# A change to a kernel

A Trainium2 kernel in raw Bass. Each change is traced through the code before it is run; then its result is given, and at the end why.

## The inputs

From the reference program:

~~~python
D_MODEL = 2048
BATCH = 1
SEQ = 256
DEPTH = 1
CHUNK = 64
N_MEM = 256
FOX_HEADS = 16
FOX_HEAD_DIM = 128
FOX_WIDTH = FOX_HEADS * FOX_HEAD_DIM
CONV_WIDTH = 2048
CONV_TAPS = 3
MEM_HEADS = 4
MEM_HEAD_DIM = 128
MEM_WIDTH = MEM_HEADS * MEM_HEAD_DIM
D_FF = 5632
Q_BLOCK = 128
N_BRANCH = 2
EPS = 1e-6
FORGET_BIAS_INIT = 3.0
W_IN_COLS = 3 * FOX_WIDTH + FOX_HEADS + 3 * CONV_WIDTH + N_BRANCH * D_MODEL
kernel_name = "hybrid_fox_shortconv_macaron_sandwich"
_drawn_inputs = setup_inputs
def setup_inputs(seed: int = 0) -> dict:
    key = jax.random.key(seed)
    ks = jax.random.split(key, 32)
    f32 = jnp.float32
    def w(k, shape, fan_in):
        return jax.random.normal(k, shape, f32) * (fan_in ** -0.5)
    def gain(k, shape):
        return 1.0 + 0.05 * jax.random.normal(k, shape, f32)
    L, D = DEPTH, D_MODEL
    return {
        "x": jax.random.normal(ks[0], (BATCH, SEQ, D), f32),
        "mem": jax.random.normal(ks[1], (BATCH, N_MEM, D), f32),
        "ffn1_pre_g": gain(ks[2], (L, D)),
        "ffn1_w13": w(ks[3], (L, D, 2 * D_FF), D),
        "ffn1_w2": w(ks[4], (L, D_FF, D), D_FF),
        "ffn1_post_g": gain(ks[5], (L, D)),
        "mix_pre_g": gain(ks[6], (L, D)),
        "w_in": w(ks[7], (L, D, W_IN_COLS), D),
        "forget_bias": FORGET_BIAS_INIT + 0.1 * jax.random.normal(ks[8], (L, FOX_HEADS), f32),
        "gate_bias": 0.02 * jax.random.normal(ks[9], (L, N_BRANCH, D), f32),
        "conv_w": w(ks[10], (L, CONV_TAPS, CONV_WIDTH), CONV_TAPS),
        "conv_b": 0.02 * jax.random.normal(ks[11], (L, CONV_WIDTH), f32),
        "w_out": w(ks[12], (L, D, D), D),
        "mix_post_g": gain(ks[13], (L, D)),
        "mem_q_pre_g": gain(ks[14], (L, D)),
        "mem_kv_g": gain(ks[15], (L, D)),
        "w_mq": w(ks[16], (L, D, MEM_WIDTH), D),
        "w_mkv": w(ks[17], (L, D, 2 * MEM_WIDTH), D),
        "w_mo": w(ks[18], (L, MEM_WIDTH, D), MEM_WIDTH),
        "mem_post_g": gain(ks[19], (L, D)),
        "ffn2_pre_g": gain(ks[20], (L, D)),
        "ffn2_w13": w(ks[21], (L, D, 2 * D_FF), D),
        "ffn2_w2": w(ks[22], (L, D_FF, D), D_FF),
        "ffn2_post_g": gain(ks[23], (L, D)),
    }
def setup_inputs(seed=0):
    import zlib
    import numpy as np
    out = dict(_drawn_inputs(seed))
    spreads = {}
    factors = {'forget_bias': 42.408,
     'gate_bias': 8.0,
     'conv_b': 4.39,
     'ffn2_pre_g': 2.999,
     'ffn2_post_g': 4.321}
    for name, (base, spread) in spreads.items():
        noise = np.random.default_rng([zlib.crc32(name.encode()), seed]).standard_normal(out[name].shape)
        drawn = base * np.exp(spread * noise) if base else spread * noise
        out[name] = __import__('jax').numpy.asarray(drawn.astype(out[name].dtype))
    for name, factor in factors.items():
        out[name] = (out[name] * factor).astype(out[name].dtype)
    return out
~~~

## The kernel

This version passes the check below. Parts that the changes do not touch are left out, as marked.

~~~python
from contextlib import ExitStack
import concourse.bass as bass
from concourse import mybir
P = 128
T = 256
D = 2048
KD = D // P
DFF = 5632
KF = DFF // P
H = 16
MH = 4
SCALE = float(P) ** -0.5
EPS = 1e-6
NEG = -1e30
UK = 2
GT = 4
# ... lines 17 to 23 left out
G1 = DFF // 256
U1 = KD // UK
G2 = D // (GT * P)
U2 = KF // UK
PAIRS = H // 2
UM = 4 * U1
UO = MH // UK
F1A, F1A_G = 0, 0
F1B, F1B_G = F1A + G1 * U1, F1A_G + G1
MIX, MIX_G = F1B + G2 * U2, F1B_G + G2
MIX1, MIX1_G = MIX + UM + 2, MIX_G + 5
WO, WO_G = MIX1 + (PAIRS - 1) * UM, MIX1_G + (PAIRS - 1) * 4
MKV, MKV_G = WO + G2 * U1, WO_G + G2
MQ, MQ_G = MKV + 2 * U1, MKV_G + 2
MO, MO_G = MQ + U1, MQ_G + 1
F2A, F2A_G = MO + G2 * UO, MO_G + G2
# ... lines 40 to 46 stand in the diff
        ends.append(n)
    return ends
# ... lines 49 to 54 stand in the diff
PAR_ROWS = (P, NPAR - P)
B_NORM, B_S, B_PT, B_Y = 4, 5, 6, 7
B_SCORE = (B_S, B_NORM)
class Chain:
    def __init__(self, eng, sem):
        self.eng, self.sem, self.n, self.loop = eng, sem, 0, None
    def step(self, ins):
        self.n += 1
        ins.then_inc(self.sem, 1)
# ... lines 64 to 75 left out
def build(nc, a, out):
    with ExitStack() as ctx:
        def sem(name):
            return ctx.enter_context(nc.semaphore(name))
        at = [(nc.sbuf_base + 63) // 32 * 32]
        def place(name, shape, dt=F32, offset=None):
            size = 4
            for n in shape[1:]:
                size *= n
            size = (size + 31) // 32 * 32
            if offset is None:
                offset, at[0] = at[0], at[0] + size
            return nc.alloc_sbuf_tensor_at(name, shape, dt, offset=offset)
        h = place("h", [P, KD, T])
        xs_at = at[0]
        xs = place("xs", [P, KD, 2, T], F32R)
        f = place("f", [P, KD, T], offset=xs_at + KD * T * 4)
        raw = place("raw", [P, RING, UW])
        w_hi = place("w_hi", [P, RING, UW], F32R)
# ... lines 95 to 102 stand in the diff
        mask = place("mask", [P, P])
        par = place("par", [P, NPAR])
        prm = place("prm", [P, KD, 6])
        fbias = place("fbias", [H, 1])
        sq = place("sq", [P, 2, 2 * T])
        sqsum = place("sqsum", [P, 2 * T])
# ... lines 109 to 114 left out
        mrg = place("mrg", [P, KD, 2, T], F32R, arena)
# ... lines 116 to 135 left out
        fz = place("fz", [H, 8, T], F32, memr_at)
# ... lines 137 to 156 left out
        ps = ctx.enter_context(nc.psum_tensor("ps", [P, 8, 512], F32))
# ... lines 158 to 170 left out
        grp_out = sem("grp_out")
# ... lines 172 to 175 left out
        sq_ready = sem("sq_ready")
        sq_added = sem("sq_added")
# ... lines 178 to 183 stand in the diff
        dve_own = sem("dve_own")
        pool_own = sem("pool_own")
# ... lines 186 to 198 left out
        ncm_done = sem("ncm_done")
        z_ready = sem("z_ready")
        taps_done = sem("taps_done")
# ... lines 202 to 215 left out
        m_ready = sem("m_ready")
# ... lines 217 to 236 left out
        def slot_of(n):
            return n % RING
# ... lines 239 to 242 left out
        def _(sp):
# ... lines 244 to 246 left out
            def load(n0, src, per=0, i=None):
                n = n0
                if n >= RING:
                    sp.wait_ge(lo_done, of(n - RING + 1, per, i))
                s = slot_of(n)
                if len(src.shape) == 4:
                    dst = raw[:, s, :].rearrange("p (k s n) -> p k s n", k=src.shape[1], s=2)
                    halves = [(dst[:, :, b, :], src[:, :, b, :]) for b in range(2)]
                else:
                    dst = raw[:, s, :].rearrange("p (k n) -> p k n", k=src.shape[1])
                    mid = src.shape[1] // 2
                    halves = [(dst[:, :mid, :], src[:, :mid, :]), (dst[:, mid:, :], src[:, mid:, :])]
                for to, frm in halves:
                    sp.dma_start(to, frm).then_inc(landed[s], 16)
            def columns(w, u, c, width=GT * P):
                return w[:, UK * u:UK * u + UK, bass.ds(c, width)]
            def two_columns(w, u, c):
                return w[:, UK * u:UK * u + UK, :, bass.ds(c, 2 * P)]
            def ffn(w13, w2, n13, n2):
# ... lines 266 to 269 left out
                with sp.Fori(0, G1 - 1) as i:
                    for u in range(U1):
                        load(n13 + U1 + u, two_columns(w13, u, i * 256 + 256), U1, i)
                with sp.Fori(0, G2 // 2) as i:
                    for m in range(2):
                        for u in range(U2):
                            load(n2 + m * U2 + u, columns(w2, u, i * 1024 + m * 512), 2 * U2, i)
            ffn(a["ffn1_w13"], a["ffn1_w2"], F1A, F1B)
            w_in = a["w_in"].rearrange("o (k p) n -> p (o k) n", p=P)
            cx = 3 * D + H
# ... lines 280 to 289 stand in the diff
            sp.wait_ge(w_used, MIX1)
            sp.dma_start(memr[:, :, :], a["mem"].rearrange("o (b p) n -> p (o b) n", p=P)).then_inc(mem_landed, 16)
# ... lines 292 to 295 left out
            with sp.Fori(0, G2) as i:
                for u in range(U1):
                    load(WO + u, columns(w_out, u, i * 512), U1, i)
# ... lines 299 to 308 left out
        def _(act):
# ... lines 310 to 321 left out
            def unit(n0, per=0, i=None):
                s = slot_of(n0)
                act.wait_ge(landed[s], of(32 * (n0 // RING + 1), 32 * (per // RING), i))
                if n0 >= RING:
                    act.wait_ge(w_used, of(n0 - RING + 1, per, i))
                nc.scalar.copy(w_hi[:, s, :], raw[:, s, :]).then_inc(hi_done, 1)
            def units(n0, count):
# ... lines 329 to 335 left out
                for j in range(loops * RING, count):
# ... lines 337 to 344 stand in the diff
                for k in (2 * kp, 2 * kp + 1):
                    ins = nc.scalar.activation(xs[:, k, 0, :], h[:, k, :], ACT.Copy, scale=par[:, gain + k:gain + k + 1])
                ins.then_inc(xhi_ready, 1)
                square_pair(norm, kp, h[:, 2 * kp:2 * kp + 2, :])
            def input_and_units(base, norm, gain, n0):
                for kp in range(HP):
# ... lines 351 to 353 left out
            def branch_out(norm, grp, m):
                act.wait_ge(grp_out, grp + 1)
# ... lines 356 to 361 left out
            def ffn(k, base, norm, gain, n13, n2, grp2):
# ... lines 363 to 375 left out
                silu(k, G1 - 1)
                for m in range(G2):
                    units(n2 + m * U2 + RING, U2 if m < G2 - 1 else U2 - RING)
                    if m < G2 - 1:
# ... lines 380 to 383 left out
            for u in range(RING):
# ... lines 385 to 391 stand in the diff
                act.wait_ge(grp_out, p * 4 + MIX1_G)
# ... lines 393 to 403 left out
            def pair_params(i):
                if not isinstance(i, int) or i > 0:
                    act.wait_ge(taps_done, i)
                nc.scalar.copy(prp[:, :, :], prm[:, bass.ds(i * 2, 2), :]).then_inc(prm_set, 1)
# ... lines 408 to 420 stand in the diff
                    pair_params(0)
# ... lines 422 to 437 left out
            for j in range(G2 * U1):
                unit(WO + j)
                if j == 0:
                    pair_starts(PAIRS - 1)
                if j == 3:
                    gates(PAIRS - 1)
                if j == 4:
                    head_exp(PAIRS - 1, 0)
# ... lines 446 to 452 stand in the diff
                                             accum_out=mst[:, b:b + 1]).then_inc(msq_done, 1)
                for kp in range(HP):
# ... lines 455 to 497 left out
        def _(dve):
# ... lines 499 to 504 left out
            def unit(n0, per=0, i=None):
                s = slot_of(n0)
                dve.wait_ge(hi_done, of(n0 + 1, per, i))
                nc.vector.tensor_tensor(w_lo[:, s, :], raw[:, s, :], w_hi[:, s, :].bitcast(F32),
                                        ALU.subtract).then_inc(lo_done, 1)
# ... lines 510 to 518 left out
                    unit(n0 + j)
            def group_done(grp, per=0, i=None):
# ... lines 521 to 530 stand in the diff
                    ins = nc.vector.scalar_tensor_tensor(
                        out=xs[:, k, 1, :], in0=h[:, k, :], scalar=par[:, gain + k:gain + k + 1],
                        in1=xs[:, k, 0, :].bitcast(F32), op0=ALU.mult, op1=ALU.subtract)
                ins.then_inc(x_ready, 1)
            def input_and_units(base, gain, n0, update):
                update(0)
                for kp in range(HP):
                    if kp + 1 < HP:
# ... lines 539 to 542 left out
            def branch_tiles(grp, m):
                group_done(grp)
                nc.vector.tensor_copy(f[:, 4 * m:4 * m + 4, :], banks(grp)).then_inc(grp_out, 1)
            def branch_norm(gain, kp):
                for k in (2 * kp, 2 * kp + 1):
                    ins = nc.vector.scalar_tensor_tensor(
                        out=f[:, k, :], in0=f[:, k, :], scalar=par[:, gain + k:gain + k + 1],
                        in1=r_out[:, :], op0=ALU.mult, op1=ALU.mult)
                ins.then_inc(t_ready, 1)
# ... lines 552 to 558 stand in the diff
                nc.vector.tensor_tensor(up[:, :, :], banks(par_grp, 1, 1), tile_tokens(r_in, 2), ALU.mult).then_inc(grp_out, 1)
            def gate_times_up(k, grp, n, per=0, i=None):
                dve.wait_ge(silu_done, of(k * G1 + n + 1, per, i))
                dve.wait_ge(grp_out, of(grp + 1, per, i))
                own.step(nc.vector.tensor_tensor(up[:, :, :], gt[:, :, :], up[:, :, :], ALU.mult))
                own.settle()
                where = bass.ds(2 * n if i is None else i * (2 * per) + 2 * n, 2)
                own.step(nc.vector.tensor_copy(g[:, where, 0, :], up[:, :, :]))
# ... lines 567 to 569 left out
            def ffn(k, base, norm, gain, n13, grp13, n2, grp2, update):
                input_and_units(base, gain, n13, update)
                for j in range(U1, 2 * U1):
# ... lines 573 to 579 stand in the diff
                with dve.Fori(0, (G1 - 2) // 2) as i:
                    own.enter(i, 4)
# ... lines 582 to 588 left out
                own.leave((G1 - 2) // 2)
# ... lines 590 to 592 left out
                gate_times_up(k, grp2 - 1, G1 - 1)
                for m in range(G2):
                    units(n2 + m * U2 + RING, U2 if m < G2 - 1 else U2 - RING)
                    if m < G2 - 1:
# ... lines 597 to 602 stand in the diff
            own.settle()
            nc.vector.tensor_copy(prm[:, :, 0:4].rearrange("p k f -> p f k"),
                                  par[:, C_CW:NPAR].rearrange("p (f k) -> p f k", f=4))
            nc.vector.tensor_scalar(prm[:, :, 4:6].rearrange("p k f -> p f k"),
                                    par[:, C_GB:C_CW].rearrange("p (f k) -> p f k", f=2),
                                    -1.0, None, ALU.mult).then_inc(par_ready, 1)
# ... lines 609 to 620 left out
            def pair_qk(p, grp, par_grp, per=0, i=None):
                group_done(grp, per, i)
                nc.vector.tensor_tensor(qk[:, :, :], banks(par_grp), tile_tokens(r_in, 4), ALU.mult).then_inc(grp_out, 1)
            def pair_vc(p, grp, par_grp, per=0, i=None):
                group_done(grp, per, i)
                nc.vector.tensor_tensor(vc[:, :, :], banks(par_grp), tile_tokens(r_in, 4), ALU.mult).then_inc(grp_out, 1)
# ... lines 627 to 629 left out
            def pair_bc(p, grp, par_grp, per=0, i=None):
# ... lines 631 to 633 left out
                nc.vector.tensor_tensor(bc[:, :, :], banks(par_grp), tile_tokens(r_in, 4), ALU.mult).then_inc(grp_out, 1)
            def pair_taps(p):
# ... lines 636 to 641 left out
                for tap in (1, 2):
                    for t in range(2):
                        ins = nc.vector.scalar_tensor_tensor(out=yc[:, t, :], in0=zp[:, t, tap:tap + T], scalar=prp[:, t, tap:tap + 1],
# ... lines 645 to 648 left out
                ins.then_inc(taps_done, 1)
            def pair_gates(p, grp, par_grp, per=0, i=None):
                group_done(grp, per, i)
                nc.vector.tensor_tensor(gat[:, :, :], banks(par_grp), tile_tokens(r_in, 4), ALU.mult)                    .then_inc(grp_out, 1)
# ... lines 653 to 657 left out
            def pair_decay(p):
                dve.wait_ge(ncr_landed, p * 16 + 16)
                dve.wait_ge(cq_set, p + 1)
                for hd in range(2):
# ... lines 662 to 664 left out
                    ins = nc.vector.scalar_tensor_tensor(out=ncm[:, hd, 2 * P:3 * P], in0=ncr[:, hd, P:T], scalar=cq[:, 1, hd:hd + 1],
                                                         in1=mask[:, :], op0=ALU.add, op1=ALU.add)
# ... lines 667 to 673 stand in the diff
                nc.vector.reduce_max(st[:, hd, 0:1], lg[:, hd, 0:P], AX_X)
                own.step(nc.vector.reduce_max(st[:, hd, 1:2], lg[:, hd, P:3 * P], AX_X))
                own.settle()
                nc.vector.tensor_scalar(st[:, hd, 0:2], st[:, hd, 0:2], -1.0, None, ALU.mult).then_inc(l_ready, 1)
            def head_probs(p, hd):
                dve.wait_ge(e_done, p * 2 + hd + 1)
                own.step(nc.vector.reciprocal(st[:, hd, 4:6], st[:, hd, 2:4]))
                own.settle()
                nc.vector.tensor_scalar(lg[:, hd, 0:P], lg[:, hd, 0:P], st[:, hd, 4:5], None, ALU.mult)
                nc.vector.tensor_scalar(lg[:, hd, P:3 * P], lg[:, hd, P:3 * P], st[:, hd, 5:6], None, ALU.mult).then_inc(p_ready, 1)
            def head_pt(p, hd):
                dve.wait_ge(pt_full, p * 2 + hd + 1)
                nc.vector.tensor_copy(pt[:, hd, :], ps[:, B_PT, 0:3 * P]).then_inc(pt_ready, 1)
# ... lines 687 to 693 stand in the diff
                own.step(nc.vector.tensor_tensor(mg[:, :], mg[:, :], yc[:, hd, :], ALU.add))
                own.settle()
                k = bass.ds(p * 2 + hd, 1)
                mgt = mg[:, :].rearrange("p (o t) -> p o t", o=1)
                own.step(nc.vector.tensor_copy(mrg[:, k, 0, :], mgt))
                own.settle()
                nc.vector.tensor_tensor(mrg[:, k, 1, :], mgt, mrg[:, k, 0, :].bitcast(F32), ALU.subtract).then_inc(m_ready, 1)
            for j in range(U1, UM + 2):
# ... lines 702 to 712 stand in the diff
                    own.settle()
                    own.step(nc.vector.tensor_scalar(fz[:, 1, :], fz[:, 0, :], -1.0, None, ALU.mult))
# ... lines 715 to 721 stand in the diff
                    nc.vector.scalar_tensor_tensor(out=fz[:, 6, :], in0=fz[:, 3, :], scalar=-1.0, in1=fz[:, 2, :],
# ... lines 723 to 743 stand in the diff
                if j == 31:
                    pair_taps(0)
            dve.wait_ge(taps_done, 1)
            with dve.Fori(0, PAIRS - 1) as i:
# ... lines 748 to 783 left out
            for j in range(G2 * U1):
# ... lines 785 to 804 left out
                if j == 13:
                    dve.wait_ge(msq_done, 2)
                    nc.vector.tensor_scalar(mst[:, 2:4], mst[:, 0:2], 1.0 / D, EPS, ALU.mult, ALU.add).then_inc(mm_ready, 1)
                if j == 14:
                    dve.wait_ge(mr_ready, 1)
                    for b in range(2):
                        nc.vector.tensor_scalar(memr[:, b, :], memr[:, b, :], mst[:, 4 + b:5 + b], None, ALU.mult).then_inc(memn_ready, 1)
                for kp in range(HP):
                    if j == min(18 + 2 * kp, 31):
                        dve.wait_ge(memhi_ready, kp + 1)
                        for t in range(2):
                            k = 2 * kp + t
                            ins = nc.vector.scalar_tensor_tensor(
# ... lines 818 to 824 left out
            branch_tiles(MKV_G - 1, G2 - 1)
            branch_scale(N_MIXOUT, MKV_G)
            input_and_units(2 * HP, C_MQPRE, MKV, lambda kp: branch_norm(C_MIXPOST, kp))
            for j in range(U1, 2 * U1):
                unit(MKV + j)
                if j == 11:
                    group_done(MKV_G)
# ... lines 832 to 837 stand in the diff
                    group_done(MKV_G + 1)
                    nc.vector.tensor_copy(vt[:, :, :], banks(MKV_G + 1)).then_inc(grp_out, 1)
                if j == 7:
                    dve.wait_ge(mvt_full, 1)
                    nc.vector.tensor_copy(mvtok[:, :, :, :].rearrange("p m b d -> p (m b d)"),
# ... lines 843 to 849 stand in the diff
                dve.wait_ge(ms_full, hd + 1)
                own.step(nc.vector.reduce_max(mmx[:, hd, 0:2], ps[:, 4 + hd, :].rearrange("p (b k) -> p b k", b=2), AX_X))
                own.settle()
                nc.vector.tensor_scalar(mmx[:, hd, 0:2], mmx[:, hd, 0:2], -SCALE, None, ALU.mult).then_inc(mmax_ready, 1)
            for hd in range(MH):
                dve.wait_ge(mexp_done, hd + 1)
                own.step(nc.vector.reciprocal(mmx[:, hd, 4:6], mmx[:, hd, 2:4]))
# ... lines 857 to 885 left out
        def _(pool):
# ... lines 887 to 897 left out
            def add_squares(norm, kp):
                c = norm * HP + kp
                pool.wait_ge(sq_ready, c + 1)
                if kp == 0:
                    if norm > 0:
# ... lines 903 to 921 stand in the diff
                for kp in range(HP):
                    if kp + 1 < HP:
# ... lines 924 to 928 left out
            for kp in range(HP):
                add_squares(N_F1, kp)
            inverse_rms(N_F1)
# ... lines 932 to 938 stand in the diff
            def pair_conv_gate(p):
                pool.wait_ge(sig_ready, p + 1)
                pool.wait_ge(ycb_done, p + 1)
                nc.gpsimd.tensor_tensor(yc[:, :, :], yc[:, :, :], gat[:, 2:4, :], ALU.mult).then_inc(ymix_ready, 1)
            own.step(nc.gpsimd.memset(zp[:, :, 0:2], 0.0))
            own.settle()
            pair_conv(0, lambda: pool.wait_ge(grp_out, MIX_G + 4))
            with pool.Fori(0, PAIRS - 1) as i:
                pair_conv_gate(i)
                pair_conv(i + 1, lambda: pool.wait_ge(grp_out, i * 4 + MIX1_G + 3))
            pair_conv_gate(PAIRS - 1)
            pool.wait_ge(mm_ready, 1)
            nc.gpsimd.tensor_tensor(mst[:, 4:6], mst[:, 2:4], mhalf[:, 0:2], ALU.pow).then_inc(mr_ready, 1)
# ... lines 952 to 955 left out
        def _(pe):
            def product(n0, grp, x, k0, first=False, last=False, ready=None, per=0, i=None, grp_per=0):
                s = slot_of(n0)
                pe.wait_ge(lo_done, of(n0 + 1, per, i))
                if ready is not None:
                    pe.wait_ge(*ready)
                if first and grp >= 2:
                    pe.wait_ge(grp_out, of(grp - 1, grp_per, i))
                for kk in range(UK):
                    for m in range(GT):
# ... lines 966 to 971 left out
                        ins = nc.tensor.matmul(o, lo, x[:, k0 + kk, 0, :], start=False,
                                               stop=last and kk == UK - 1, skip_group_check=True)
                return ins
            def unit(n0, grp, x, k0, units=U1, ready=None, per=0, i=None, grp_per=0):
                last = k0 == UK * (units - 1)
# ... lines 977 to 993 stand in the diff
                            unit(n13 + (2 + b) * U1 + u, grp13 + 2 + b, xs, UK * u, per=2 * U1, i=i, grp_per=2)
                with pe.Fori(0, G2 // 2) as i:
                    for b in range(2):
                        for u in range(U2):
# ... lines 998 to 1003 stand in the diff
            nc.tensor.transpose(ps[:, 1, 0:NPAR - P], prow[0:NPAR - P, 1, :], ident[0:NPAR - P, 0:NPAR - P]).then_inc(par_t, 1)
            for kp in range(HP):
# ... lines 1006 to 1038 left out
            def pair_values(p, grp_done):
                grp_done()
                for hd in range(2):
                    for b in range(2):
                        ins = nc.tensor.transpose(ps[:, B_Y, (hd * 2 + b) * P:(hd * 2 + b + 1) * P],
                                                  vc[:, hd, b * P:(b + 1) * P], ident[:, :])
                ins.then_inc(vt_full, 1)
# ... lines 1046 to 1057 stand in the diff
                        nc.tensor.matmul(o, hi, xs[:, k, 0, :], start=k == 0, stop=False, skip_group_check=True)
# ... lines 1059 to 1076 stand in the diff
                    nc.tensor.matmul(ps[:, B_PT, H:2 * H], tri1[:, 0:P], ftok[:, 1, :], start=False, stop=True)
# ... lines 1078 to 1085 stand in the diff
                    if j == 1:
                        head_scores(i, 0)
# ... lines 1088 to 1097 left out
                    if j == 19:
                        pe.wait_ge(y_out, i * 2 + 2)
                        pair_values(i + 1, lambda: pe.wait_ge(grp_out, i * 4 + MIX1_G + 2))
# ... lines 1101 to 1107 stand in the diff
                if j == 2:
                    head_transpose(last, 0)
# ... lines 1110 to 1114 left out
                for kp in range(HP):
                    if j == 13 + 2 * kp:
# ... lines 1117 to 1119 left out
                        for t in range(2):
                            for b in range(2):
                                k = 2 * kp + t
                                ins = nc.tensor.transpose(ps[:, 5 + kp % 2, (t * 2 + b) * P:(t * 2 + b + 1) * P],
                                                          memr[:, b, k * P:(k + 1) * P], ident[:, :])
                        ins.then_inc(memt_full, 1)
            for j in range(2 * U1):
                u = j % U1
# ... lines 1128 to 1135 stand in the diff
                    pe.wait_ge(grp_out, MKV_G + 2)
                    for hd in range(MH):
                        for b in range(2):
                            c = (hd % 2 * 2 + b) * P
                            ins = nc.tensor.transpose(ps[:, 5 + hd // 2, c:c + P], vt[:, hd, b * P:(b + 1) * P], ident[:, :])
                    ins.then_inc(mvt_full, 1)
            pe.wait_ge(mvtok_ready, 1)
            pe.wait_ge(grp_out, MQ_G + 1)
# ... lines 1144 to 1148 left out
            for hd in range(MH):
                pe.wait_ge(mp_ready, hd + 1)
                for kb in range(2):
                    for b in range(2):
                        ins = nc.tensor.transpose(ps[:, hd, (kb * 2 + b) * P:(kb * 2 + b + 1) * P],
                                                  ml[:, hd, b, kb * P:(kb + 1) * P], ident[:, :])
# ... lines 1155 to 1159 left out
                ins.then_inc(mo_full, 1)
            for j in range(G2 * UO):
# ... lines 1162 to 1167 stand in the diff
                pe.wait_ge(h_ready, 4 * HP + 2 * q + 2)
                for t in range(4):
                    ins = nc.tensor.transpose(ps[:, c, t * P:(t + 1) * P], h[:, 4 * q + t, b * P:(b + 1) * P], ident[:, :])
                ins.then_inc(ot_full, 1)
_INS = ["x", "mem", "ffn1_pre_g", "ffn1_w13", "ffn1_w2", "ffn1_post_g", "mix_pre_g", "w_in", "forget_bias",
# ... lines 1173 to 1186 left out
~~~

## The check

Each version is built for the chip and then run in the instruction-level simulator with its race detector on. The run must end, and the outputs must be finite and agree with the reference within bounds. A version can fail by a data race, a semaphore race, a deadlock, NaN or inf, wrong values, a read of memory that it has not written, or a refusal by the build. The simulator fills memory that was never written with NaN and refuses most reads of bytes that still belong to an earlier tile.

## Change 1, to the kernel above

~~~diff
--- before.py
+++ after.py
@@ -40,7 +40,7 @@
 F2B, F2B_G = F2A + G1 * U1, F2A_G + G1
 def group_ends():
     ends, n = [], 0
-    sizes = ([U1] * G1 + [U2] * G2 + [U1, 2, U1, U1, U1] + [U1] * 4 * (PAIRS - 1) + [U1] * G2
+    sizes = ([U1] * G1 + [U2] * G2 + [U1, U1, 2, U1, U1] + [U1] * 4 * (PAIRS - 1) + [U1] * G2
              + [U1] * 3 + [UO] * G2 + [U1] * G1 + [U2] * G2)
     for size in sizes:
         n += size
@@ -49,6 +49,8 @@
 ENDS = group_ends()
 N_F1, N_F1OUT, N_MIX, N_MIXOUT, N_MQ, N_MOUT, N_F2, N_F2OUT = range(8)
 HP = KD // 2
+def added(norm, kp):
+    return norm * HP - norm // 2 * 2 + kp
 (C_F1PRE, C_F1POST, C_MIXPRE, C_MIXPOST, C_MQPRE, C_MKV, C_MPOST, C_F2PRE,
  C_F2POST, C_GB, _C1, C_CW, _C2, _C3, C_CB) = range(0, 15 * KD, KD)
 NPAR = 15 * KD
@@ -95,8 +97,10 @@
         w_lo = place("w_lo", [P, RING, UW], F32R)
         r_in = place("r_in", [P, T])
         r_out = place("r_out", [P, T])
-        ms = place("ms", [P, T])
-        mhalf = place("mhalf", [P, T])
+        ms = place("ms", [P, 2])
+        mhalf = place("mhalf", [P, 2])
+        rtok = place("rtok", [P, 2])
+        diag = place("diag", [P, 2, P])
         ident = place("ident", [P, P])
         tri1 = place("tri1", [P, T])
         ones = tri1[:, P:T]
@@ -178,6 +182,9 @@
         sum_full = sem("sum_full")
         ms_ready = sem("ms_ready")
         r_ready = sem("r_ready")
+        diag_ready = sem("diag_ready")
+        r_full = sem("r_full")
+        r_set = sem("r_set")
         gate_in = sem("gate_in")
         silu_done = sem("silu_done")
         g_ready = sem("g_ready")
@@ -280,10 +287,10 @@
             kinds = [(0, D), (2 * D, cx - 2 * D), (cx + D, D), (cx + 3 * D, D)]
             views = [w_in[:, :, c:c + 2 * step].rearrange("p k (s n) -> p k s n", s=2) for c, step in kinds]
             for j in range(UM):
-                if j == U1:
+                if j == 2 * U1:
                     for u in range(2):
-                        load(MIX + U1 + u, w_in[:, 8 * u:8 * u + 8, 3 * D:3 * D + P])
-                load(MIX + j + (2 if j >= U1 else 0), two_columns(views[j // U1], j % U1, 0))
+                        load(MIX + 2 * U1 + u, w_in[:, 8 * u:8 * u + 8, 3 * D:3 * D + P])
+                load(MIX + j + (2 if j >= 2 * U1 else 0), two_columns(views[j // U1], j % U1, 0))
             with sp.Fori(0, PAIRS - 1) as i:
                 for j in range(UM):
                     load(MIX1 + j, two_columns(views[j // U1], j % U1, i * 256 + 256), UM, i)
@@ -337,8 +344,10 @@
                     unit(n0 + j)
             def square_pair(norm, kp, src):
                 c = norm * HP + kp
-                if c >= 2:
-                    act.wait_ge(sq_added, c - 1)
+                if kp >= 2:
+                    act.wait_ge(sq_added, added(norm, kp - 1))
+                elif norm > 0:
+                    act.wait_ge(sum_full, norm)
                 nc.scalar.activation(sq[:, c % 2, :], src.rearrange("p k t -> p (k t)"), ACT.Square).then_inc(sq_ready, 1)
             def input_pair(base, norm, gain, kp):
                 act.wait_ge(h_ready, base + kp + 1)
@@ -385,7 +394,7 @@
                 unit(MIX + u)
             branch_out(N_F1OUT, MIX_G - 1, G2 - 1)
             def pair_starts(p):
-                act.wait_ge(ncm_done, p)
+                act.wait_ge(ncm_done, p + 1)
                 nc.scalar.copy(cq[:, :, :], ctok[:, :, bass.ds(p * 2, 2)]).then_inc(cq_set, 1)
                 act.dma_start(ncr[:, :, :], crow[:, bass.ds(p * 2, 2), :].broadcast_to([P, 2, T])).then_inc(ncr_landed, 16)
             def gates(p):
@@ -408,13 +417,13 @@
             input_and_units(HP, N_MIX, C_MIXPRE, MIX)
             for j in range(U1, UM + 2):
                 unit(MIX + j)
-                if j == 14:
+                if j == 22:
                     act.wait_ge(f_na, 1)
                     nc.scalar.activation(fz[:, 2, :], fz[:, 1, :], ACT.Exp).then_inc(f_e, 1)
-                if j == 16:
+                if j == 24:
                     act.wait_ge(f_y, 1)
                     nc.scalar.activation(fz[:, 4, :], fz[:, 3, :], ACT.Ln).then_inc(f_ln, 1)
-                if j == 23:
+                if j == 31:
                     act.wait_ge(f_c, 1)
                     act.dma_start(crow.rearrange("o h t -> (o h) t"), fz[:, 7, :]).then_inc(crow_stored, 16)
                 if j == 22:
@@ -446,7 +455,7 @@
                 if j == 5:
                     head_exp(PAIRS - 1, 1)
                 if j == 12:
-                    act.wait_ge(m_ready, H)
+                    act.wait_ge(m_ready, H + 1)
                     act.wait_ge(mem_landed, 16)
                     for b in range(2):
                         nc.scalar.activation(junk[:, b, :], memr[:, b, :], ACT.Square,
@@ -521,10 +530,16 @@
                 dve.wait_ge(w_used, of(ENDS[grp], per * U1, i))
             def mean(norm, weight=1.0):
                 dve.wait_ge(sum_full, norm + 1)
-                if norm > 0:
-                    dve.wait_ge(r_ready, norm)
-                nc.vector.tensor_scalar(ms[:, :], ps[:, B_NORM, 0:T], 1.0 / (D * weight * weight),
+                nc.vector.tensor_scalar(ms[:, :], ps[:, B_NORM, 0:2], 1.0 / (D * weight * weight),
                                         EPS / (weight * weight), ALU.mult, ALU.add).then_inc(ms_ready, 1)
+            def spread(norm):
+                dve.wait_ge(r_ready, norm + 1)
+                for b in range(2):
+                    ins = nc.vector.tensor_scalar(diag[:, b, :], ident[:, :], rtok[:, b:b + 1], None, ALU.mult)
+                ins.then_inc(diag_ready, 1)
+                dve.wait_ge(r_full, norm + 1)
+                nc.vector.tensor_copy((r_out if norm % 2 else r_in)[:, :], ps[:, B_NORM, T:2 * T]).then_inc(r_set, 1)
+                dve.wait_ge(r_set, norm + 1)
             def input_lo(base, gain, kp):
                 dve.wait_ge(xhi_ready, base + kp + 1)
                 for k in (2 * kp, 2 * kp + 1):
@@ -552,7 +567,7 @@
             def branch_scale(norm, grp, weight=1.0):
                 mean(norm, weight)
                 dve.wait_ge(grp_out, grp)
-                dve.wait_ge(r_ready, norm + 1)
+                spread(norm)
             def gate_up_out(k, grp, par_grp, per=0, i=None):
                 group_done(grp, per, i)
                 nc.vector.tensor_tensor(gt[:, :, :], banks(par_grp, 0, 1), tile_tokens(r_in, 2), ALU.mult).then_inc(gate_in, 1)
@@ -573,7 +588,7 @@
                     unit(n13 + j)
                     if j == U1 + 3:
                         mean(norm)
-                        dve.wait_ge(r_ready, norm + 1)
+                        spread(norm)
                         gate_up_out(k, grp13, grp13)
                     if j == U1 + 4:
                         gate_times_up(k, grp13, 0)
@@ -597,6 +612,8 @@
                         branch_tiles(grp2 + m, m)
             nc.vector.memset(tri1[:, :], 1.0).then_inc(consts_set, 1)
             nc.vector.memset(mhalf[:, :], -0.5).then_inc(consts_set, 1)
+            dve.sem_inc(ncm_done, 1)
+            dve.sem_inc(m_ready, 1)
             dve.wait_ge(par_t, 1)
             nc.vector.tensor_copy(par[:, 0:P], ps[:, 0, 0:P])
             own.step(nc.vector.tensor_copy(par[:, P:NPAR], ps[:, 1, 0:NPAR - P]))
@@ -667,7 +684,7 @@
                 ins.then_inc(ncm_done, 1)
             def head_logits(p, hd):
                 dve.wait_ge(s_full, p * 2 + hd + 1)
-                dve.wait_ge(ncm_done, p + 1)
+                dve.wait_ge(ncm_done, p + 2)
                 own.step(nc.vector.scalar_tensor_tensor(out=lg[:, hd, :], in0=ps[:, B_SCORE[hd], 0:3 * P], scalar=SCALE,
                                                         in1=ncm[:, hd, :], op0=ALU.mult, op1=ALU.add))
                 own.settle()
@@ -687,7 +704,7 @@
             def head_merge(p, hd):
                 dve.wait_ge(y_full, p * 2 + hd + 1)
                 dve.wait_ge(sig_ready, p + 1)
-                dve.wait_ge(m_ready, p * 2 + hd)
+                dve.wait_ge(m_ready, p * 2 + hd + 1)
                 nc.vector.tensor_tensor(mg[:, :], ps[:, B_Y, 0:T], gat[:, hd, :], ALU.mult).then_inc(y_out, 1)
                 dve.wait_ge(ymix_ready, p + 1)
                 dve.wait_ge(y_out, p * 2 + hd + 1)
@@ -702,11 +719,11 @@
                 unit(MIX + j)
                 if j == 11:
                     mean(N_MIX)
-                    dve.wait_ge(r_ready, N_MIX + 1)
+                    spread(N_MIX)
                     pair_qk(0, MIX_G, MIX_G)
-                if j == 13:
-                    group_done(MIX_G + 1)
-                    own.step(nc.vector.tensor_tensor(fz[:, 0, :], ps[0:H, (MIX_G + 1) % 2 * 2, 0:T], r_in[0:H, :], ALU.mult))
+                if j == 21:
+                    group_done(MIX_G + 2)
+                    own.step(nc.vector.tensor_tensor(fz[:, 0, :], ps[0:H, (MIX_G + 2) % 2 * 2, 0:T], r_in[0:H, :], ALU.mult))
                     own.settle()
                     dve.wait_ge(par_landed, 13 * 16)
                     own.step(nc.vector.tensor_scalar(fz[:, 0, :], fz[:, 0, :], fbias[:, 0:1], None, ALU.add))
@@ -715,7 +732,7 @@
                     own.settle()
                     nc.vector.tensor_tensor(fz[:, 1, :], fz[:, 0, :], fz[:, 1, :], ALU.min).then_inc(f_na, 1)
                     nc.vector.tensor_scalar(fz[:, 5, :], fz[:, 0, :], 0.0, None, ALU.min).then_inc(grp_out, 1)
-                if j == 15:
+                if j == 23:
                     dve.wait_ge(f_e, 1)
                     nc.vector.tensor_scalar(fz[:, 3, :], fz[:, 2, :], 1.0, None, ALU.add).then_inc(f_y, 1)
                     dve.wait_ge(f_y, 1)
@@ -723,21 +740,22 @@
                                                    op0=ALU.add, op1=ALU.subtract)
                     own.step(nc.vector.reciprocal(fz[:, 7, :], fz[:, 3, :]))
                     own.settle()
-                if j == 17:
+                if j == 25:
                     dve.wait_ge(f_ln, 1)
                     own.step(nc.vector.tensor_tensor(fz[:, 6, :], fz[:, 6, :], fz[:, 7, :], ALU.mult))
                     own.step(nc.vector.tensor_tensor(fz[:, 5, :], fz[:, 5, :], fz[:, 4, :], ALU.subtract))
                     own.settle()
                     nc.vector.tensor_tensor(fz[:, 5, :], fz[:, 5, :], fz[:, 6, :], ALU.add).then_inc(f_log, 1)
-                if j == 19:
+                if j == 27:
                     dve.wait_ge(f_tok, 1)
                     nc.vector.tensor_copy(ftok[:, :, :], ps[:, B_S, 0:2 * H].rearrange("p (b h) -> p b h", h=H)).then_inc(f_tokc, 1)
-                if j == 21:
-                    pair_vc(0, MIX_G + 2, MIX_G + 2)
+                if j == 19:
+                    pair_vc(0, MIX_G + 1, MIX_G + 1)
+                if j == 29:
                     dve.wait_ge(f_cum, 1)
                     nc.vector.tensor_copy(ctok[:, :, :], ps[:, B_PT, 0:2 * H].rearrange("p (b h) -> p b h", h=H))
                     nc.vector.tensor_scalar(fz[:, 7, :], ps[0:H, B_PT, T:2 * T], -1.0, None, ALU.mult).then_inc(f_c, 1)
-                if j == 25:
+                if j == 23:
                     pair_vtok(0)
                 if j == 29:
                     pair_bc(0, MIX_G + 3, MIX_G + 3)
@@ -832,6 +850,7 @@
                     nc.vector.tensor_copy(kt[:, :, :], banks(MKV_G)).then_inc(grp_out, 1)
                 if j == 15:
                     mean(N_MQ)
+                    spread(N_MQ)
             for j in range(U1):
                 unit(MQ + j)
                 if j == 3:
@@ -843,7 +862,6 @@
                                           ps[:, 5:7, :].rearrange("p b n -> p (b n)")).then_inc(mvtok_ready, 1)
             for j in range(RING):
                 unit(MO + j)
-            dve.wait_ge(r_ready, N_MQ + 1)
             group_done(MQ_G)
             nc.vector.tensor_tensor(qt[:, :, :], banks(MQ_G), tile_tokens(r_in, MH), ALU.mult).then_inc(grp_out, 1)
             for hd in range(MH):
@@ -903,19 +921,18 @@
                         pool.wait_ge(sum_full, norm)
                     ins = nc.gpsimd.tensor_copy(sqsum[:, :], sq[:, c % 2, :])
                 else:
-                    pool.wait_ge(sq_added, c)
+                    pool.wait_ge(sq_added, added(norm, kp))
                     ins = nc.gpsimd.tensor_tensor(sqsum[:, :], sqsum[:, :], sq[:, c % 2, :], ALU.add)
                 ins.then_inc(sq_added, 1)
             def inverse_rms(norm):
                 pool.wait_ge(ms_ready, norm + 1)
-                r = r_out if norm % 2 else r_in
-                nc.gpsimd.tensor_tensor(r[:, :], ms[:, :], mhalf[:, :], ALU.pow).then_inc(r_ready, 1)
+                nc.gpsimd.tensor_tensor(rtok[:, :], ms[:, :], mhalf[:, :], ALU.pow).then_inc(r_ready, 1)
             def update(n, kp):
                 pool.wait_ge(t_ready, n * HP + kp + 1)
                 nc.gpsimd.tensor_tensor(h[:, 2 * kp:2 * kp + 2, :], h[:, 2 * kp:2 * kp + 2, :],
                                         f[:, 2 * kp:2 * kp + 2, :], ALU.add).then_inc(h_ready, 1)
             def branch_and_input(n, norm):
-                for kp in range(HP):
+                for kp in range(HP - 2):
                     add_squares(norm, kp)
                 inverse_rms(norm)
                 update(n, 0)
@@ -932,7 +949,8 @@
             branch_and_input(0, N_F1OUT)
             def pair_conv(p, grp_done):
                 grp_done()
-                pool.wait_ge(taps_done, p)
+                if not isinstance(p, int):
+                    pool.wait_ge(taps_done, p)
                 nc.gpsimd.tensor_tensor(zp[:, :, 2:T + 2], bc[:, 2:4, :], vc[:, 2:4, :], ALU.mult).then_inc(z_ready, 1)
                 pool.wait_ge(taps_done, p + 1)
                 nc.gpsimd.tensor_tensor(yc[:, :, :], yc[:, :, :], bc[:, 0:2, :], ALU.mult).then_inc(ycb_done, 1)
@@ -977,17 +995,34 @@
                 ins = product(n0, grp, x, k0, k0 == 0, last, ready, per, i, grp_per)
                 ins.then_inc(w_used, 1)
             def sums(norm):
-                pe.wait_ge(sq_added, (norm + 1) * HP)
+                parts = [sqsum]
+                if norm % 2:
+                    pe.wait_ge(sq_ready, (norm + 1) * HP)
+                    parts = [sqsum, sq[:, 0, :], sq[:, 1, :]]
+                pe.wait_ge(sq_added, added(norm, HP - 2 if norm % 2 else HP))
                 if norm > 0:
-                    pe.wait_ge(ms_ready, norm)
-                nc.tensor.matmul(ps[:, B_NORM, 0:T], ones, sqsum[:, 0:T], start=True, stop=False)
-                nc.tensor.matmul(ps[:, B_NORM, 0:T], ones, sqsum[:, T:2 * T], start=False, stop=True).then_inc(sum_full, 1)
+                    pe.wait_ge(r_set, norm)
+                for b in range(2):
+                    for n, part in enumerate(parts):
+                        for t in range(2):
+                            c = t * T + b * P
+                            ins = nc.tensor.matmul(ps[:, B_NORM, b:b + 1], part[:, c:c + P], ones[:, 0:1],
+                                                   start=n + t == 0, stop=n == len(parts) - 1 and t == 1)
+                ins.then_inc(sum_full, 1)
+            def spread(norm):
+                pe.wait_ge(diag_ready, norm + 1)
+                for b in range(2):
+                    ins = nc.tensor.matmul(ps[:, B_NORM, T + b * P:T + (b + 1) * P], ones, diag[:, b, :],
+                                           start=True, stop=True)
+                ins.then_inc(r_full, 1)
             def ffn(k, base, norm, n13, grp13, n2, grp2):
                 for b in range(2):
                     for u in range(U1):
                         unit(n13 + b * U1 + u, grp13 + b, xs, UK * u, ready=(x_ready, base + u + 1) if b == 0 else None)
                         if b == 1 and u == 0:
                             sums(norm)
+                        if b == 1 and u == 1:
+                            spread(norm)
                 with pe.Fori(0, (G1 - 2) // 2) as i:
                     for b in range(2):
                         for u in range(U1):
@@ -998,6 +1033,7 @@
                             unit(n2 + b * U2 + u, grp2 + b, g, UK * u, U2, (g_ready, k * G1 + u + 1) if b == 0 else None,
                                  2 * U2, i, 2)
                 sums(norm + 1)
+                spread(norm + 1)
             pe.wait_ge(ident_set, 2)
             pe.wait_ge(par_landed, 13 * 16)
             nc.tensor.transpose(ps[:, 0, 0:P], prow[:, 0, :], ident[:, :])
@@ -1046,12 +1082,12 @@
             for j in range(UM + 2):
                 if j < U1:
                     unit(MIX + j, MIX_G, xs, UK * j, ready=(x_ready, HP + j + 1))
-                elif j < U1 + 2:
-                    fu, s = j - U1, slot_of(MIX + j)
+                elif 2 * U1 <= j < 2 * U1 + 2:
+                    fu, s = j - 2 * U1, slot_of(MIX + j)
                     pe.wait_ge(lo_done, MIX + j + 1)
                     if fu == 0:
-                        pe.wait_ge(grp_out, MIX_G)
-                    o = ps[:, (MIX_G + 1) % 2 * 2, 0:T]
+                        pe.wait_ge(grp_out, MIX_G + 1)
+                    o = ps[:, (MIX_G + 2) % 2 * 2, 0:T]
                     for kk in range(8):
                         k = fu * 8 + kk
                         hi, lo = w_hi[:, s, kk * P:(kk + 1) * P], w_lo[:, s, kk * P:(kk + 1) * P]
@@ -1059,18 +1095,20 @@
                         nc.tensor.matmul(o, hi, xs[:, k, 1, :], start=False, stop=False, skip_group_check=True)
                         ins = nc.tensor.matmul(o, lo, xs[:, k, 0, :], start=False, stop=k == KD - 1, skip_group_check=True)
                     ins.then_inc(w_used, 1)
-                    if fu == 1:
-                        sums(N_MIX)
                 else:
-                    b = (j - 2) // U1
-                    unit(MIX + j, MIX_G + 1 + b, xs, UK * ((j - 2) % U1))
-                if j == 15:
+                    b = j // U1 if j < 2 * U1 else (j - 2) // U1 + 1
+                    unit(MIX + j, MIX_G + b, xs, UK * ((j if b < 2 else j - 2) % U1))
+                if j == 8:
+                    sums(N_MIX)
+                if j == 9:
+                    spread(N_MIX)
+                if j == 23:
                     pe.wait_ge(f_log, 1)
                     for b in range(2):
                         ins = nc.tensor.matmul(ps[:, B_S, b * H:(b + 1) * H], fz[:, 5, b * P:(b + 1) * P],
                                                ident[0:H, 0:H], start=True, stop=True)
                     ins.then_inc(f_tok, 1)
-                if j == 17:
+                if j == 25:
                     pe.wait_ge(f_tokc, 1)
                     nc.tensor.matmul(ps[:, B_PT, 0:H], tri1[:, 0:P], ftok[:, 0, :], start=True, stop=True)
                     nc.tensor.matmul(ps[:, B_PT, H:2 * H], ones, ftok[:, 0, :], start=True, stop=False)
@@ -1078,8 +1116,8 @@
                     nc.tensor.matmul(ps[0:H, B_PT, T:2 * T], ftok[:, 0, :], tri1[:, :], start=True, stop=False, skip_group_check=True)
                     nc.tensor.matmul(ps[0:H, B_PT, T + P:2 * T], ftok[:, 1, :], tri1[:, 0:P], start=False, stop=True,
                                      skip_group_check=True).then_inc(f_cum, 1)
-                if j == 21:
-                    pair_values(0, lambda: pe.wait_ge(grp_out, MIX_G + 3))
+                if j == 19:
+                    pair_values(0, lambda: pe.wait_ge(grp_out, MIX_G + 2))
             with pe.Fori(0, PAIRS - 1) as i:
                 for j in range(UM):
                     unit(MIX1 + j, MIX1_G + j // U1, xs, UK * (j % U1), per=UM, i=i, grp_per=4)
@@ -1101,7 +1139,7 @@
             last = PAIRS - 1
             for j in range(G2 * U1):
                 u = j % U1
-                unit(WO + j, WO_G + j // U1, mrg, UK * u, ready=(m_ready, 2 * u + 2) if j < U1 else None)
+                unit(WO + j, WO_G + j // U1, mrg, UK * u, ready=(m_ready, 2 * u + 3) if j < U1 else None)
                 if j == 0:
                     head_scores(last, 0)
                     head_scores(last, 1)
@@ -1128,8 +1166,12 @@
                 unit(MKV + j, MKV_G + j // U1, mem, UK * u, ready=(mem_ready, u + 1) if j < U1 else None)
                 if j == 1:
                     sums(N_MIXOUT)
+                if j == 2:
+                    spread(N_MIXOUT)
                 if j == 12:
                     sums(N_MQ)
+                if j == 13:
+                    spread(N_MQ)
             for u in range(U1):
                 unit(MQ + u, MQ_G, xs, UK * u, ready=(x_ready, 2 * HP + u + 1))
                 if u == 3:
@@ -1162,6 +1204,7 @@
                 u = j % UO
                 unit(MO + j, MO_G + j // UO, osp, UK * u, UO, (os_ready, 2 * u + 2) if j < UO else None)
             sums(N_MOUT)
+            spread(N_MOUT)
             ffn(1, 3 * HP, N_F2, F2A, F2A_G, F2B, F2B_G)
             for c in range(8):
                 b, q = c % 2, c // 2
~~~

### Trace

1. Hunks, in order.
   - `sizes`: the 2-unit forget group moves from second to third in the MIX phase.
   - `added(norm, kp)` is new.
   - `ms` and `mhalf` shrink to [P,2]; `rtok` [P,2] and `diag` [P,2,P] are new; so are semaphores `diag_ready`, `r_full`, `r_set`.
   - SP loads the forget weights at MIX+16 and MIX+17.
   - ACT: `square_pair` waits, `ncm_done` and `m_ready` offsets, forget steps at j 22, 24, 31.
   - DVE: `mean` reads two columns of `B_NORM`; `spread` writes `diag` and copies bank 4 columns T:2T into `r_in` or `r_out`; two `sem_inc`; MIX steps move.
   - Pool: odd norms add six pairs; pow goes to `rtok`; the taps wait for an int p is dropped.
   - PE: new `sums` and `spread`; forget block, transposes and `m_ready` thresholds move.

2. Squares counts. HP = 8, so `added(n,0)` is 0, 8, 14, 22, 28, 36, 42, 50 for norms 0 to 7. Pool makes 8 additions for even norms and 6 for odd, which gives exactly those starts. For odd norm 1, kp 7 waits 8+6 = 14 and Pool supplies 14. kp 6 waits 13, the addition of kp 4, which frees `sq[:,0,:]`. Pool's own add waits `added(norm, kp)`, the previous one. The counts agree.

3. Can ACT overwrite `sq` while PE reads it? PE reads `sq` 0 and 1 for odd norms after `sq_ready` (norm+1)*8. The next norm's kp 0 and 1 wait `sum_full >= norm`, incremented by the last matmul of `sums(norm-1)`; later kp follow on the same queue and wait on additions. `sqsum` at kp 0 also waits `sum_full`. Does any norm keep eight Pool additions? `branch_and_input` uses `range(HP - 2)` for its branch norm. The tail calls at 952 to 955 are left out, but no other adding routine for odd norms is printed. This closes on the printed lines.

4. Arithmetic. In `sums`, lhsT is `part[:, c:c+P]` (K 128, M 128) and rhs is `ones[:, 0:1]`, so column b at partition m holds the sum for token b*128+m. c covers t*256+b*128 for both k of a pair. Odd norms add pairs 6 and 7 through the extra parts. `spread` forms ones.T @ diag = r[n] on every partition, at columns 256 to 511, one bank. The Trainium skill's PSUM page says `first_mm` clears bits over the bank but not data; b=0 has stopped before b=1 starts, so column 0 survives, and `mean` reads written columns only.

5. Ordering of the r chain. `sum_full` → `ms` → `ms_ready` → Pool `rtok` → `r_ready` → DVE `diag` → `diag_ready` → PE → `r_full` → DVE copy → `r_set`. PE's next `sums` waits `r_set >= norm`, so bank 4 is not written under the copy. The removed `r_ready` wait in `mean` is covered by the earlier `spread`, which waits `r_ready`. Pool's next `rtok` write follows a later `ms_ready`, after DVE passed `r_full`. DVE reads its own `r_in` or `r_out` after `wait_ge(r_set, norm+1)`, a semaphore being one of the cures that the Vector page names for a stale same-engine read after write.

6. `ident` is a new DVE read. PE waits `ident_set` 2 before the parameter transposes, and DVE waits `par_t` early. That orders it.

7. Bank 4 is also `B_SCORE[1]` and memory score bank 4+0. The first pair scores need `qk`, which DVE writes after `spread(N_MIX)` at j 11. Memory scores wait `grp_out` MQ_G+1, after `spread(N_MQ)`. The final transposes wait `h_ready`, which follows the last r. No overlap.

8. Ring progress. `per` 44 must be a multiple of RING, and so must 16 and 32; RING 4 fits. Then DVE's unit n needs `w_used >= n-3`.
   - FFN: PE stops in `spread` after unit 9, 10 used; DVE unit 11 needs 8.
   - N_MIX: PE stops after j 9; DVE j 11 needs 8.
   - N_MQ: PE stops after 13; DVE j 15 needs 12.
   - N_MIXOUT: PE needs lo of MKV+2 before its `spread`, while DVE sits in `branch_scale`. The old `sums` at j 1 already needed MKV+1. Whether DVE prepares four MKV units stands in lines left out; ACT's `for u in range(RING)` before `branch_out` is that form at MIX. A residual risk.
   - N_MOUT and FFN ends: all earlier units are used, so four prepared units fit.

9. MIX groups. MIX_G = 26. Group 26 uses banks 0,1; 27 uses 2,3; forget 28 uses bank 0; 29 uses 2,3; 30 uses 0,1. Forget waits `grp_out` 27, the qk evacuation. Group 29 waits 28, vc at DVE j 19: DVE unit 19 needs `w_used` +16 and PE has 18. Group 30, at PE j 26, waits 29, the forget evacuation at DVE j 21. DVE increments in order: qk 11, vc 19, forget 21, bc 29. `ENDS` for groups +1 and +2 are MIX+16 and MIX+18, matching the loads. PE indices: j 18 gives (18-2)//8+1 = 3, j 33 gives 4, and k offset (j-2)%8 starts at 0.

10. Forget chain. DVE 21 → ACT 22 → DVE 23 → ACT 24 → DVE 25 `f_log`. PE waits for it after unit 23, 24 used; DVE 25 needs 22. PE 25 waits `f_tokc` from DVE 27, which needs 24 against 26. `f_cum` reaches DVE 29, then `f_c` reaches ACT 31, below the bound 34. `pair_values(0)` at PE 19 waits `grp_out` 28 from DVE 19, which needs 16; `pair_vtok` at 23 follows. The `crow_stored` wait is in lines left out; nothing printed places it before j 31.

11. Offsets. DVE adds 1 to `ncm_done` and `m_ready` before any pair work. `pair_starts(p)` p+1, `head_logits` p+2, `head_merge` 2p+hd+1, `mrg` 2u+3 and ACT H+1 all shift by exactly one. One engine makes every increment, and its `sem_inc` on each semaphore comes before its compute increments, so here no threshold has two sources. Dropping the wait for `pair_conv(0)` removes a wait for zero; the Fori calls keep theirs.

12. Legality and space. Pool touches only SBUF. fp32 writes go to PSUM by matmul only. `ms` and `mhalf` shrink by about 2 KiB while `diag` adds 1 KiB. `mhalf[:, 0:2]` still fits.

13. No printed line shows a fault. The riskiest access is PE's direct read of `sq` for odd norms, closed by `sq_ready` at (norm+1)*HP and the ACT wait on `sum_full`. The remaining doubt lies in unseen lines, namely MKV preparation and the `crow_stored` placement. The forecast is a pass.

Verdict before the run: it passes the check (chance of passing: 82 in 100).

### Result

The version passed the check.

## Why change 1 passed

A near version deadlocked:

~~~text
DeadlockException: Deadlock detected!
simulate(): machine quiescent with 46 timeline(s) still parked — deadlock:
  core 0 I-2793: parked on SemWait { wait: SyncWait { sync_type: semaphore, id: 117, ant_name: Some("w_used"), wait_mode: sem_ge_imm, wait_value: Some(275), wait_reg: None }, receive_overhead_ns: 8 }
  core 0 I-4257: parked on SemWait { wait: SyncWait { sync_type: semaphore, id: 129, ant_name: Some("r_full"), wait_mode: sem_ge_imm, wait_value: Some(3), wait_reg: None }, receive_overhead_ns: 7 }
[cut]
~~~

From that version to this one (the hunks that bear on the fault; 8 others are left out):

~~~diff
--- before.py
+++ after.py
@@ -722,7 +722,7 @@
                     spread(N_MIX)
                     pair_qk(0, MIX_G, MIX_G)
-                if j == 13:
-                    group_done(MIX_G + 1)
-                    own.step(nc.vector.tensor_tensor(fz[:, 0, :], ps[0:H, (MIX_G + 1) % 2 * 2, 0:T], r_in[0:H, :], ALU.mult))
+                if j == 21:
+                    group_done(MIX_G + 2)
+                    own.step(nc.vector.tensor_tensor(fz[:, 0, :], ps[0:H, (MIX_G + 2) % 2 * 2, 0:T], r_in[0:H, :], ALU.mult))
                     own.settle()
                     dve.wait_ge(par_landed, 13 * 16)
@@ -1082,10 +1083,10 @@
                 if j < U1:
                     unit(MIX + j, MIX_G, xs, UK * j, ready=(x_ready, HP + j + 1))
-                elif j < U1 + 2:
-                    fu, s = j - U1, slot_of(MIX + j)
+                elif 2 * U1 <= j < 2 * U1 + 2:
+                    fu, s = j - 2 * U1, slot_of(MIX + j)
                     pe.wait_ge(lo_done, MIX + j + 1)
                     if fu == 0:
-                        pe.wait_ge(grp_out, MIX_G)
-                    o = ps[:, (MIX_G + 1) % 2 * 2, 0:T]
+                        pe.wait_ge(grp_out, MIX_G + 1)
+                    o = ps[:, (MIX_G + 2) % 2 * 2, 0:T]
                     for kk in range(8):
                         k = fu * 8 + kk
@@ -1095,12 +1096,12 @@
                         ins = nc.tensor.matmul(o, lo, xs[:, k, 0, :], start=False, stop=k == KD - 1, skip_group_check=True)
                     ins.then_inc(w_used, 1)
-                    if fu == 1:
-                        sums(N_MIX)
                 else:
-                    b = (j - 2) // U1
-                    unit(MIX + j, MIX_G + 1 + b, xs, UK * ((j - 2) % U1))
-                if j == 10:
+                    b = j // U1 if j < 2 * U1 else (j - 2) // U1 + 1
+                    unit(MIX + j, MIX_G + b, xs, UK * ((j if b < 2 else j - 2) % U1))
+                if j == 8:
+                    sums(N_MIX)
+                if j == 9:
                     spread(N_MIX)
-                if j == 15:
+                if j == 23:
                     pe.wait_ge(f_log, 1)
                     for b in range(2):
~~~

It holds because PE reaches `spread(N_MIX)` before any wait that needs the first q/k evacuation. On DVE, `spread(N_MIX)` stands before `pair_qk(0, MIX_G, MIX_G)`, so `grp_out` stays at MIX_G = 26 until PE has raised `r_full` to 3. In this version unit MIX+8 opens group 27 and waits only for `grp_out` 26. `sums` runs at `if j == 8:` and `spread` at `if j == 9:`. The first wait for 27 is the forget block's `pe.wait_ge(grp_out, MIX_G + 1)` at j 16.

In the near version the forget units were j 8 and 9, and `spread(N_MIX)` stood after `unit(MIX + 10)`. That unit opened group 28, and `pe.wait_ge(grp_out, of(grp - 1, grp_per, i))` asked for 27. Only `pair_qk` supplies 27, and it sat behind DVE's `r_full` wait.

The message fits. I-4257, likely DVE, is parked on `r_full` 3. MIX = 264 and ten units were used, so `w_used` stopped at 274. I-2793, likely ACT's `unit`, waits for 275. PE's own parked wait is not in the printed part.

The old kernel was safe because `r_in` came from Pool, with no PE step between `sums` and `r_ready`. The rule comes from the code.

On a chip. No chip run of this version is shown, and a pass in the simulator leaves that open.

The trace in hindsight. The forecast was right. Steps 8 and 9 decided it. Step 8 has PE at `spread` after j 9 with DVE j 11 able to run, and step 9 has the forget block waiting for `grp_out` 27. The trace never joined the two: that `spread` stands ahead of the first wait for 27 was not said, so the main risk is closed only in part. Step 13 instead named the direct read of `sq` as riskiest.



Step 8 rested on RING 4, whose line is left out, and on unseen MKV preparation. Step 10 left the `crow_stored` placement open, and step 3 the left-out Pool calls. The pass settles these for the simulator.

To carry over. When a PE matmul is inserted into a chain that DVE must finish before it evacuates a group, check that PE issues that matmul before its first unit or block whose `grp_out` wait needs that evacuation.
